# A change to a kernel

A Trainium2 kernel in raw Bass. Each change is traced through the code before it is run; then its result is given, and at the end why.

## The inputs

From the reference program:

~~~python
D_MODEL = 1024
BATCH = 1
SEQ = 512
DEPTH = 2
DEC_BATCH = 8
DEC_SEQ = 8
PAST_LEN = 1024
PAGE_SIZE = 128
N_A = DEPTH // 2
N_B = DEPTH - N_A
A_HEADS = 8
A_DK = 128
A_DV = 128
A_QK = A_HEADS * A_DK
A_VD = A_HEADS * A_DV
QKV_W = 2 * A_QK + A_VD
A_IN = QKV_W + A_VD + 2 * A_HEADS
A_CONV = 4
A_CHUNK = 64
B_HEADS = 8
B_DH = 64
B_VD = 2 * B_DH
B_QD = 2 * B_HEADS * B_DH
B_KVD = B_QD + B_HEADS * B_VD
ROPE_THETA = 10000.0
Q_BLOCK = 128
D_FF = 2816
F_CONV = 3
EPS = 1e-6
kernel_name = 'yoco_gdn_diffattn_convffn_step'
_drawn_inputs = setup_inputs
def setup_inputs(seed: int = 0) -> dict:
    key = jax.random.key(seed)
    ks = iter(jax.random.split(key, 40))
    f32 = jnp.float32
    def nrm(shape, scale):
        return jax.random.normal(next(ks), shape, f32) * scale
    def gain(shape):
        return 1.0 + nrm(shape, 0.02)
    n_pages = PAST_LEN // PAGE_SIZE
    n_used = DEC_BATCH * n_pages
    n_pool = n_used + max(n_used // 4, 1)
    page_table = jax.random.permutation(next(ks), n_pool)[:n_used].reshape(
        DEC_BATCH, n_pages).astype(jnp.int32)
    A = jax.random.uniform(next(ks), (N_A, A_HEADS), f32, 1.0, 16.0)
    dt = jnp.exp(jax.random.uniform(next(ks), (N_A, A_HEADS), f32, math.log(1e-3), math.log(1e-1)))
    return {
        'x_prompt': nrm((BATCH, SEQ, D_MODEL), 1.0),
        'x_sample': nrm((DEC_BATCH, DEC_SEQ, D_MODEL), 1.0),
        'state_delta': nrm((N_A, DEC_BATCH, A_HEADS, A_DK, A_DV), 0.1),
        'state_dconv': nrm((N_A, DEC_BATCH, A_CONV - 1, QKV_W), 1.0),
        'state_fconv': nrm((DEPTH, DEC_BATCH, F_CONV - 1, D_FF), 1.0),
        'cache_k': nrm((n_pool, PAGE_SIZE, 2 * B_HEADS, B_DH), 1.0),
        'cache_v': nrm((n_pool, PAGE_SIZE, B_HEADS, B_VD), 1.0),
        'page_table': page_table,
        'a_norm': gain((N_A, D_MODEL)),
        'a_w_in': nrm((N_A, D_MODEL, A_IN), D_MODEL ** -0.5),
        'a_conv_w': nrm((N_A, A_CONV, QKV_W), A_CONV ** -0.5),
        'a_A_log': jnp.log(A),
        'a_dt_bias': dt + jnp.log(-jnp.expm1(-dt)),
        'a_o_gain': gain((N_A, A_DV)),
        'a_w_out': nrm((N_A, A_VD, D_MODEL), A_VD ** -0.5),
        'kv_norm': gain((D_MODEL,)),
        'w_kv': nrm((D_MODEL, B_KVD), D_MODEL ** -0.5),
        'b_norm': gain((N_B, D_MODEL)),
        'b_w_q': nrm((N_B, D_MODEL, B_QD), D_MODEL ** -0.5),
        'b_lambda': nrm((N_B, 4, B_DH), 0.1),
        'b_subln': gain((N_B, B_VD)),
        'b_w_out': nrm((N_B, B_HEADS * B_VD, D_MODEL), (B_HEADS * B_VD) ** -0.5),
        'f_norm': gain((DEPTH, D_MODEL)),
        'f_w_up': nrm((DEPTH, D_MODEL, 2 * D_FF), D_MODEL ** -0.5),
        'f_conv_w': nrm((DEPTH, F_CONV, D_FF), F_CONV ** -0.5),
        'f_w_down': nrm((DEPTH, D_FF, D_MODEL), D_FF ** -0.5),
        'final_norm': gain((D_MODEL,)),
    }
def setup_inputs(seed=0):
    import zlib
    import numpy as np
    out = dict(_drawn_inputs(seed))
    spreads = {}
    factors = {'a_o_gain': 3.75, 'kv_norm': 2.85, 'b_norm': 5.566, 'b_subln': 6.295, 'final_norm': 2.79}
    for name, (base, spread) in spreads.items():
        noise = np.random.default_rng([zlib.crc32(name.encode()), seed]).standard_normal(out[name].shape)
        drawn = base * np.exp(spread * noise) if base else spread * noise
        out[name] = __import__('jax').numpy.asarray(drawn.astype(out[name].dtype))
    for name, factor in factors.items():
        out[name] = (out[name] * factor).astype(out[name].dtype)
    return out
~~~

## The kernel

This version passes the check below. Parts that the changes do not touch are left out, as marked.

~~~python
from contextlib import ExitStack
import concourse.bass as bass
from concourse import mybir
F32 = mybir.dt.float32
FR = mybir.dt.float32r
I32 = mybir.dt.int32
ALU = mybir.AluOpType
ACT = mybir.ActivationFunctionType
AX = mybir.AxisListType
P = 128
D = 1024
KB = D // P
SEQ = 512
NS = 8
TS = 8
ST = NS * TS
T = SEQ + ST
HALF = T // 2
TD = T + ST
NT = SEQ // P
H = 8
QKV = 3 * H * P
NQ = QKV // P
A_IN = QKV + H * P + 2 * H
CA = 4
CF = 3
FF = 2816
NF = FF // P
PAST = 1024
PAGE = 128
NPG = PAST // PAGE
EPS = 1e-6
LAM_INIT = 0.8 - 0.6 * 0.7408182206817179
SA = CA - 1 + TS
SF = CF - 1 + TS
LA = SEQ + CA - 1 + NS * SA
LF = SEQ + CF - 1 + NS * SF
RA = NS * (CA - 1) + CA
RF = NS * (CF - 1) + CF
TA = (NS + 1) * (CA - 1)
TF = (NS + 1) * (CF - 1)
DELTA_LINKS, DELTA_ACT, DELTA_POOL, PROMPT_LINKS = 28, 8, 8, 20
C_ID, C_ONE, C_PROMPT, C_SAMPLE = 0, 128, 256, 768
C_SAME = 1280
C_SEQ16 = 1408
C_CAUSAL = 1424
C_NEW = 1552
C_COS = 2064
C_SIN = 2384
C_MAP = 2704
C_END = 2706
O_BASE = 16512
O_HT = 0
O_ACC = O_HT + KB * T
O_SQ = O_ACC + T
O_RB = O_SQ + T
O_C = O_RB + T
O_SM = O_C + 2720
O_S = O_SM + 1100
O_NT = O_S + H * P
O_W = O_NT + 2 * KB * TD
O_R = O_W + 12288
END = 53144
def yoco_step(nc, io):
# ... lines 65 to 71 left out
    with ctx:
        placed = {}
        def place(off, n, dtype):
            assert off + n <= END, (off, n)
            before = off % 8
            if (off, n, dtype) not in placed:
                placed[off, n, dtype] = nc.alloc_sbuf_tensor_at(
                    f"{'r' if dtype is FR else 'f'}{off}_{n}", [P, before + n], dtype,
                    offset=O_BASE + 4 * (off - before))
            return placed[off, n, dtype][:, before:before + n]
        pages = nc.alloc_sbuf_tensor_at("pages", [1, NS * NPG], I32, offset=O_BASE + 4 * END)
        PS = ctx.enter_context(nc.psum_tensor("PS", [P, 8, 512], F32))
        def sem(name):
            return ctx.enter_context(nc.semaphore(name))
        def shaped(v, shape):
            if len(shape) == 2:
                v = v.rearrange("p (a b) -> p a b", a=shape[0])
            if len(shape) == 3:
                v = v.rearrange("p (a b c) -> p a b c", a=shape[0], b=shape[1])
            return v
        def size(shape):
            n = 1
            for s in shape:
                n *= s
            return n
        def at(off, *shape):
            n = size(shape)
            return shaped(place(off, n, F32), shape)
        def at_r(off, *shape):
            n = size(shape)
            return shaped(place(off, n, FR), shape)
        def as_f(off, *shape):
            n = size(shape)
            return shaped(place(off, n, FR).bitcast(F32), shape)
# ... lines 106 to 110 left out
        C = at(O_C, C_END)
        ident, ones = C[:, C_ID:C_ID + P], C[:, C_ONE:C_ONE + P]
        S = at(O_S, H, P)
        sm = [O_SM]
        def small(*shape):
            v = at(sm[0], *shape)
            n = 1
            for s in shape:
                n *= s
            sm[0] += n
            assert sm[0] <= O_S
            return v
# ... lines 123 to 166 left out
        X = at(oq, NT + 1, D)
# ... lines 168 to 181 left out
        SS = at(O_NT, 4, 16, P)
# ... lines 183 to 188 left out
        actT = at(o, NF, T); o += NF * T
# ... lines 190 to 194 left out
        dnW = [at(O_W + n * FF, NF, P) for n in range(2)]
# ... lines 196 to 199 left out
        KT = at(o, H, PAST); woutB = Slots(o, 2, P); o += 8192
        QT = at(o, H, T); oh, oh_f = at_r(o, H, T), as_f(o, H, T); o += H * T
        OT = at(o, H, T); ol = at_r(o, H, T)
# ... lines 203 to 211 left out
        QZ = at(o, NT, 2, P); o += 1024
# ... lines 213 to 216 left out
        QD = at(O_NT, 1152)
# ... lines 218 to 228 left out
        ld_dn = [sem(f"ld_dn{n}") for n in range(2)]
        ld_rf = sem("ld_rf")
        PER_WO, PER_UP, PER_DN = 16 * KB // 2, 16 * NF // 2, 16 * KB // 2
# ... lines 232 to 244 left out
        cm_done, cm_evac = sem("cm_done"), sem("cm_evac")
# ... lines 246 to 251 left out
        up_pad, up_conv, up_silu, up_act, up_tail = (sem(n) for n in ("up_pad", "up_conv", "up_silu", "up_act", "up_tail"))
# ... lines 253 to 274 left out
        B_IN, B_WO, B_DN = 0, [32, 48], [40, 56]
        W_IN, W_WO, W_UP, W_KV = 0, [32, 96], [40, 104], 84
        X_A, X_Z, X_F, X_KV, X_O = 0, 8, [16, 40], 24, 32
        def one_of(i, n=1):
            return slice(i * n, (i + 1) * n) if isinstance(i, int) else bass.ds(i * n, n)
        def halves(bank):
            return PS[:, bank:bank + 2, 0:HALF]
        def two(v):
            return v.rearrange("p (a b) -> p a b", a=2)
        def bc(v, n):
            return v.unsqueeze(2).to_broadcast([v.shape[0], v.shape[1], n])
        def bu(v, n):
            return v.unsqueeze(1).to_broadcast([v.shape[0], n, v.shape[1]])
        def u4(v):
            return v.rearrange("p (u c) -> p u c", u=4)
        class Chain:
            def __init__(self, eng, s):
                self.eng, self.s, self.n, self.off = eng, s, 0, 0
            def link(self, ins):
                self.n += 1
                ins.then_inc(self.s, 1)
                self.eng.wait_ge(self.s, self.off + self.n)
            def enter(self, off):
                self.off, self.at = off, self.n
            def leave(self, per, count):
                assert self.n - self.at == per, (self.n - self.at, per)
                self.n, self.off = self.at + per * count, 0
        R_DVE = [1, 3, 4, 5, 6, 7, 8, 9, 10, 11, 12, 14, 16, 17]
        R_ACT = [1, 2, 4, 5, 6, 7, 9, 10, 11, 13, 15]
        R_POOL = [1, 2, 14]
        ROUNDS = 17
        def upto(rounds, r):
            return sum(1 for x in rounds if x <= r)
        def turns(groups):
            if len(groups) == 1:
                return [(r, groups[0]) for r in range(1, ROUNDS + 1)]
            first, second = groups
            order = [(1, first), (1, second), (2, first)]
            for r in range(3, ROUNDS + 1):
                order += [(r, first), (r - 1, second)]
            return order + [(ROUNDS, second)]
# ... lines 316 to 318 left out
        SQK, SQQ, GX = DD, DA, E2T
        R_FREE = 14
        block = ctx.enter_context(nc.Block())
        @block.sync
        def _(sp):
# ... lines 324 to 345 left out
            def first_two(w, slots, sems):
                for n in range(2):
                    sp.dma_start(slots[n], w[:, :, n * P:(n + 1) * P]).then_inc(sems[n], 16)
            def stream(w, slots, sems, iters, done, base, started=False):
                if not started:
                    first_two(w, slots, sems)
                with sp.Fori(1, iters) as i:
                    for n in range(2):
                        sp.wait_ge(done, base + 2 * i + (n - 1))
                        sp.dma_start(slots[n], w[:, :, bass.ds(2 * P * i + n * P, P)]).then_inc(sems[n], 16)
            stream(w_in, inW.raw, ld_in, 16, w_lo, W_IN)
# ... lines 357 to 377 left out
            def ffn(l):
                n = NS * (CF - 1)
                w = f_w_up[l].rearrange("(k p) n -> p k n", p=P)
                sp.wait_ge(cm_done, B_WO[l] + 1)
                for j in range(2):
                    for v in range(2):
                        sp.dma_start(upW.raw[2 * j + v], w[:, :, v * FF + j * P:v * FF + (j + 1) * P]
                                     ).then_inc(ld_up[2 * j + v], 16)
                sp.wait_ge(cm_done, B_WO[l] + 8)
                if l:
                    sp.wait_ge(out_rows, 16 * 4)
# ... lines 389 to 397 left out
                sp.wait_ge(w_lo, W_UP[l] + 2 * NF)
                sp.dma_start(dnW[0], w_down[:, :, 0:P]).then_inc(ld_dn[0], 16)
                sp.wait_ge(up_done, NF * (l + 1))
                sp.dma_start(dnW[1], w_down[:, :, P:2 * P]).then_inc(ld_dn[1], 16)
                stream(w_down, dnW, ld_dn, 4, cm_done, B_DN[l], True)
                if l == 0:
# ... lines 404 to 411 left out
            def out_kv(n):
                c = n % 2
                for t in range(NT + 1):
# ... lines 415 to 424 left out
                    dst = (kd[0].rearrange("t h d -> t (h d)")[t * P:(t + 1) * P, c * 512:(c + 1) * 512] if t < NT
                           else sd.rearrange("s t h d -> (s t) (h d)")[:, c * 512:(c + 1) * 512])
                    sp.dma_start(dst, src).then_inc(s, 16)
            for n in range(2, 12):
                sp.wait_ge(w_lo, W_KV + n - 1)
# ... lines 430 to 437 left out
            def page(cache, ring, s, j, sems, n, free=None, count=None):
                idx = sp.value_load(pages[0:1, n], min_val=0, max_val=cache_k.shape[0] - 1)
                if free is not None:
                    sp.wait_ge(free, count)
                sp.dma_start(ring[:, j, :], cache[bass.ds(idx, 1)].rearrange("a p h d -> p (a h d)")
                             ).then_inc(sems[j], 16)
# ... lines 444 to 447 left out
            def next_k(s, dyn):
                for j in range(NPG):
                    page(cache_k, Kr, s, j, ld_kp, bass.ds(NPG * s + j, 1) if dyn else slice(NPG * s + j, NPG * s + j + 1),
                         k_tr, NPG * s + (j + 1 - NPG))
            def next_v(s, dyn):
                for j in range(NPG):
                    page(cache_v, Vr, s, j, ld_vp, bass.ds(NPG * s + j, 1) if dyn else slice(NPG * s + j, NPG * s + j + 1),
                         d_pv, (NPG + 1) * s + (j + 1 - (NPG + 1)))
            next_k(1, False)
            with sp.Fori(1, NS - 1) as s:
                next_k(s + 1, True)
                next_v(s, True)
            next_v(NS - 1, False)
            sp.wait_ge(k_tr, NPG * NS)
            sp.wait_ge(d_sc, NS)
# ... lines 463 to 474 left out
            sp.wait_ge(out_k[1], 16 * 5)
        @block.tensor
        def _(pe):
            def mm(out, lhsT, rhs, start=True, stop=True):
                return nc.tensor.matmul(out, lhsT, rhs, start=start, stop=stop)
            def tr(out, in_, n=P):
                return nc.tensor.transpose(out, in_, ident[0:n, 0:n])
            pe.wait_ge(ld_c, 16)
            pe.wait_ge(ld_g, 16 * 8)
            for m in range(KB):
                tr(PS[:, 0, 6 * m:6 * m + 6], rowsG[0:6, m * P:(m + 1) * P], 6)
            tr(PS[:, 0, 48:50], rowsH[0:2, 0:P], 2).then_inc(ct_done, 1)
            pe.wait_ge(ld_ra, 32)
            for b in range(NQ):
                last = tr(PS[:, 1 + b // 12, RA * (b % 12):RA * (b % 12 + 1)], rowsI[0:RA, b * P:(b + 1) * P], RA)
            last.then_inc(ct_done, 1)
            pe.wait_ge(ld_x, 32)
            for m in range(KB):
                if m >= 2:
                    pe.wait_ge(h_ready, m - 1)
                b = 3 + 2 * (m % 2)
                for t in range(NT):
                    tr(PS[:, b, t * P:(t + 1) * P], X[:, t, m * P:(m + 1) * P])
                tr(PS[:, b + 1, 0:ST], X[0:ST, NT, m * P:(m + 1) * P], ST).then_inc(xt_done, 1)
            def mm3(out, wh, wl, h, l, start, stop):
                mm(out, wh, h, start, False)
                mm(out, wh, l, False, False)
                return mm(out, wl, h, False, stop)
            def norm(n, bank, whole=True, tokens=None):
                pe.wait_ge(acc_ready, n + 1)
                for h in range(2 if whole else 0):
                    last = mm(PS[:, bank + h, 0:HALF], ones, acc[:, h * HALF:(h + 1) * HALF])
                if tokens is not None:
                    for t in range(NT):
                        mm(PS[:, tokens, t:t + 1], acc[:, t * P:(t + 1) * P], ones[:, 0:1])
                    mm(PS[0:ST, tokens, NT:NT + 1], acc[:, SEQ:T], ones[:, 0:1])
                    last = mm(PS[ST:P, tokens, NT:NT + 1], acc[:, SEQ:T], ones[:, 0:1])
                last.then_inc(nrm_mm, 1)
            def channels3(n2, w, wbase, h, l, base):
                with pe.Fori(0, n2) as i:
                    for n in range(2):
                        pe.wait_ge(w_lo, 2 * i + (wbase + n + 1))
                        pe.wait_ge(cm_evac, base + 2 * i + (n + 1))
                        for f in range(2):
                            c = slice(f * HALF, (f + 1) * HALF)
                            for k in range(KB):
                                last = mm3(PS[:, 2 * n + f, 0:HALF], w.hi[n][:, k, :], w.lo[n][:, k, :],
                                           h[:, k, c], l[:, k, c], k == 0, k == KB - 1)
                        last.then_inc(cm_done, 1)
            def channels(n2, w, wsem, wbase, src, kt, base):
                with pe.Fori(0, n2) as i:
                    for n in range(2):
                        pe.wait_ge(wsem[n], 16 * i + (wbase + 16))
                        pe.wait_ge(cm_evac, base + 2 * i + (n + 1))
                        for h in range(2):
                            for k in range(kt):
                                last = mm(PS[:, 2 * n + h, 0:HALF], w[n][:, k, :],
                                          src[:, k, h * HALF:(h + 1) * HALF], k == 0, k == kt - 1)
                        last.then_inc(cm_done, 1)
            pe.wait_ge(h_ready, KB)
            pe.wait_ge(ct_evac, 2)
            pe.wait_ge(ab_x, 1)
            for h in range(2):
                for k in range(KB):
                    last = mm(PS[0:16, h, 0:HALF], wabg[:, k, :], hT[:, k, h * HALF:(h + 1) * HALF],
                              k == 0, k == KB - 1)
            last.then_inc(ab_mm, 1)
            norm(0, 4, True, 6)
            pe.wait_ge(ab_ev, 1)
            for t in range(NT + 1):
                last = tr(PS[:, 7, 16 * t:16 * t + 16], abT[0:16, t * P:(t + 1) * P], 16)
            last.then_inc(ab_mm, 1)
            pe.wait_ge(xl_ready, X_A + 8)
            channels3(16, inW, W_IN, xh, xl, B_IN)
            pe.wait_ge(tailA_done, 24 + 2)
            pe.wait_ge(cm_evac, B_IN + 32 + 2)
            for b in range(NQ):
                last = tr(PS[0:TA, b // 4, (b % 4) * P:(b % 4 + 1) * P], tailA[:, b, :])
            last.then_inc(tr_done, 1)
            pe.wait_ge(tr_evac, 1)
            def delta(groups, it, sample):
                cp = C_SAMPLE if sample else C_PROMPT
                U = C[:, cp:cp + P]
                last_of = C[:, C_SAME:C_SAME + P] if sample else ones
                def before(g, r):
                    for s, rounds in ((gdv[g], R_DVE), (gac[g], R_ACT)):
                        if r in rounds:
                            pe.wait_ge(s, len(rounds) * it + upto(rounds, r))
                for r, g in turns(groups):
                    G = gA if g == 0 else gB
                    b = [4 * g + n for n in range(4)]
                    if r == 1:
                        pe.wait_ge(stgA[g], 4 * it + 4)
                        pe.wait_ge(stgP[g], 2 * it + 2)
                        pe.wait_ge(o_out[g], it + 1)
                    else:
                        before(g, r - 1)
                    def sl(s, u):
                        return G[:, s, u * P:(u + 1) * P]
                    def bk(n, u):
                        return PS[:, b[n], u * P:(u + 1) * P]
                    gt = (gateS if sample else small_gate(g))
                    if r == 1:
                        for u in range(4):
# ... lines 579 to 640 left out
                    elif r == 13:
                        for u in range(4):
                            last = mm(bk(1, u), sl(DI, u), sl(YY, u))
                    elif r == 14 and not sample:
                        for u in range(4):
                            mm(bk(2, u), sl(KHT, u), S[:, 4 * g + u, :])
# ... lines 647 to 674 left out
            def small_gate(g):
                return gtile[:, 4 * g:4 * g + 4]
            pe.wait_ge(gates, 1)
            with pe.Fori(0, NT) as i:
                gtile = gate[:, bass.ds(i, 1), :].rearrange("p a h -> p (a h)")
                delta((0, 1), i, False)
            turned_prod = S.rearrange("p (u a) n -> p u a n", a=2)
            pe.wait_ge(s_gx, 1)
            pe.wait_ge(gdv[1], NT * len(R_DVE))
            mm(PS[:, 7, 0:64], ones, gx16.rearrange("p a b -> p (a b)")).then_inc(s_dec, 1)
            delta((0,), NT, True)
            for m in range(H):
                pe.wait_ge(hn_sq, m + 1)
                if m >= 2:
                    pe.wait_ge(hn_ln, m - 1)
                for h in range(2):
                    last = mm(PS[:, 2 * (m % 2) + h, 0:HALF], ones, osq[:, m, h * HALF:(h + 1) * HALF])
                last.then_inc(hn_mm, 1)
            for u in range(4):
                pe.wait_ge(s_vexp, u + 1)
                if u:
                    pe.wait_ge(s_upd, u)
                for c in range(4):
                    last = mm(PS[:, 4 + c, :], gA[:, KD, u * P:(u + 1) * P],
                              vexp[:, u, 4 * c:4 * c + 4, :].rearrange("p a n -> p (a n)"))
                last.then_inc(s_upd_mm, 1)
            pe.wait_ge(xl_ready, X_Z + 8)
            channels3(4, woutA, W_WO[0], zh, zl, B_WO[0])
            def ffn(l):
                pe.wait_ge(ld_rf, 32 * (l + 1))
                pe.wait_ge(cm_evac, B_WO[l] + 8 + 2)
                for j in range(NF):
                    last = tr(PS[:, 6, RF * j:RF * (j + 1)], rowsF[0:RF, j * P:(j + 1) * P], RF)
                last.then_inc(ct_done, 1)
                norm(1 + 2 * l, 4)
                pe.wait_ge(xl_ready, X_F[l] + 8)
                pe.wait_ge(ct_evac, 3 + l)
                with pe.Fori(0, NF // 2) as i:
                    for j in range(2):
                        pe.wait_ge(up_act, NF * l + 2 * i + (j + 1))
                        if j:
                            pe.wait_ge(rb_ready, 2 + 2 * l)
                        for v in range(2):
                            pe.wait_ge(w_lo, 4 * i + (W_UP[l] + 2 * j + v + 1))
                            for h in range(2):
                                c = slice(h * HALF, (h + 1) * HALF)
                                for k in range(KB):
                                    last = mm3(PS[:, 4 * j + 2 * v + h, 0:HALF], upW.hi[2 * j + v][:, k, :],
                                               upW.lo[2 * j + v][:, k, :], xh[:, k, c], xl[:, k, c],
                                               k == 0, k == KB - 1)
                        last.then_inc(up_done, 1)
                pe.wait_ge(up_act, NF * (l + 1) + 2)
                channels(4, dnW, ld_dn, PER_DN * l, actT, NF, B_DN[l])
                pe.wait_ge(up_tail, NF * (l + 1) + 2)
                pe.wait_ge(cm_evac, B_DN[l] + 8 + 2)
                for j in range(NF):
                    last = tr(PS[0:TF, 2 + j // 4, (j % 4) * P:(j % 4 + 1) * P], tailF[:, j, :])
                last.then_inc(tr_done, 1)
            ffn(0)
            pe.wait_ge(tr_evac, 2)
            norm(2, 0, False, 7)
            pe.wait_ge(xl_ready, X_KV + 8)
            pe.wait_ge(dup, 2)
            def kv_turn(r):
                rows = P if r % 5 < NT else ST
                pe.wait_ge(rope_done, r + 1)
                if r >= 2:
                    pe.wait_ge(kt_ev, r - 1)
                for q in range(4):
                    last = tr(PS[:, 5 + r % 2, q * P:q * P + rows], tok[r % 2][0:rows, q * P:(q + 1) * P], rows)
                last.then_inc(kt_tr, 1)
            for n in range(6):
                for h in range(2):
                    pe.wait_ge(w_lo, W_KV + 2 * n + h + 1)
                    for t in range(NT + 1):
                        if h == 0 and n in (1, 2):
                            pe.wait_ge(rope_read, 5 * (n - 1) + t + 1)
                        elif h == 0 and n in (3, 4):
                            pe.wait_ge(v_done, 5 * (n - 3) + t + 1)
                        elif h == 0 and n == 5:
                            pe.wait_ge(rope_read, 10 + t + 1)
                        c = slice(t * P, (t + 1) * P)
                        for k in range(KB):
                            last = mm3(PS[:, t, 256 * h:256 * h + 256], xh[:, k, c], xl[:, k, c],
                                       kvW.hi[h][:, k, :], kvW.lo[h][:, k, :], k == 0, k == KB - 1)
                        if h:
                            last.then_inc(kv_mm, 1)
                        elif t == NT:
                            last.then_inc(kv_half, 1)
                        if n in (0, 1, 4, 5) and h and t:
                            kv_turn(5 * (n if n < 2 else n - 2) + t - 1)
                        if n in (1, 2, 5) and h == 0 and t == 0:
                            kv_turn({1: 4, 2: 9, 5: 14}[n])
            kv_turn(19)
            pe.wait_ge(kt_ev, 20)
            pe.wait_ge(v_done, 10)
            def scores(p, qt):
                if qt == 0:
                    pe.wait_ge(pq, 2 * p + 3)
                pe.wait_ge(pex, 4 * p + qt + 3)
                for m in range(2):
                    last = mm(PS[:, 2 * (qt % 2) + m, 0:(qt + 1) * P], QZ[:, qt, m, :],
                              KTp[:, one_of(p), 0:(qt + 1) * P].rearrange("p a n -> p (a n)"))
                last.then_inc(psc, 1)
            def turn_probs(p, qt):
                pe.wait_ge(pam, 4 * p + qt + 5)
                pe.wait_ge(pae, 4 * p + qt + 3)
                for kt in range(qt + 1):
                    last = tr(PS[:, 4 + qt % 2, kt * P:(kt + 1) * P], Am[qt % 2][:, kt * P:(kt + 1) * P])
                last.then_inc(pat, 1)
            def values(p, qt):
                pe.wait_ge(pae, 4 * p + qt + 5)
                pe.wait_ge(poe, 4 * p + qt + 3)
                for kt in range(qt + 1):
                    last = mm(PS[:, 6 + qt % 2, 0:P], ATm[qt % 2][:, kt * P:(kt + 1) * P],
                              Vp[:, kt, one_of(p, P)], kt == 0, kt == qt)
                last.then_inc(ppv, 1)
            def turn(p, qt):
                pe.wait_ge(pov, 4 * p + qt + 1)
                tr(PS[:, 6 + qt % 2, P:2 * P], om[qt % 2]).then_inc(pot, 1)
            def head(p, more):
                for qt in range(NT):
                    turn_probs(p, qt)
                    if qt:
                        turn(p, qt - 1)
                    if qt < 2:
                        scores(p, qt + 2)
                    elif more:
                        scores(p + 1, qt - 2)
                    values(p, qt)
                turn(p, NT - 1)
            scores(0, 0)
            scores(0, 1)
            with pe.Fori(0, H - 1) as p:
                head(p, True)
            head(H - 1, False)
            pe.wait_ge(poe, 4 * H + 4)
            def turn_pages(s, first):
                for j in range(NPG):
                    pe.wait_ge(ld_kp[j], 16 * s + 16)
                    if not (first and j < 2):
                        ev = k_evA if j % 2 == 0 else k_evD
                        pe.wait_ge(ev, 4 * s + j // 2)
                    b = 3 + 2 * (j % 2)
                    for q in range(H):
                        last = tr(PS[:, b + q // 4, (q % 4) * P:(q % 4 + 1) * P], Kr[:, j, q * P:(q + 1) * P])
                    last.then_inc(k_tr, 1)
            def scores(s, between=None):
                pe.wait_ge(d_q, s + 1)
                pe.wait_ge(k_evA, 4 * s + 4)
                pe.wait_ge(k_evD, 4 * s + 4)
                for c in (2, 0, 1):
                    if c == 1 and between is not None:
                        between()
                    for q in range(H):
                        rhs = KT[:, q, c * 512:(c + 1) * 512] if c < 2 else KTn[:, q, :]
                        last = mm(PS[:, c, 0:512 if c < 2 else ST], QD[:, q * P:(q + 1) * P], rhs,
                                  q == 0, q == H - 1)
                last.then_inc(d_sc, 1)
            def select(s):
                pe.wait_ge(d_ov, 2 * s + 2)
                for q in range(H):
                    last = mm(PS[:, 7, TS * q:TS * (q + 1)], Od[:, q * P:(q + 1) * P], sel[:, TS * q:TS * (q + 1)])
                last.then_inc(d_sel, 1)
# ... lines 839 to 892 left out
        def _(dve):
            V = nc.vector
            ch = Chain(dve, dve_ch)
            link = ch.link
            def copy(out, in_):
                return V.tensor_copy(out, in_)
            def tt(out, a, b, op):
                return V.tensor_tensor(out, a, b, op)
# ... lines 901 to 909 left out
            copy(cstA[:, :, :].rearrange("p (a b) c -> p a (b c)", a=2), PS[:, 1:3, 0:12 * RA]).then_inc(ct_evac, 1)
            def low(k, base, n):
                dve.wait_ge(xh_ready, base + k + 1)
                if n is None:
                    tt(xl[:, k, 0:T], hT[:, k, :], xh_f[:, k, 0:T], ALU.subtract).then_inc(xl_ready, 1)
                else:
                    V.scalar_tensor_tensor(xl[:, k, 0:T], hT[:, k, :], gT[:, k, n:n + 1], xh_f[:, k, 0:T],
                                           ALU.mult, ALU.subtract).then_inc(xl_ready, 1)
            def double(base):
                dve.wait_ge(xl_ready, base + 8)
                copy(xl[:, :, T:TD], xl_f[:, :, SEQ:T]).then_inc(dup, 1)
            dve.wait_ge(ld_ab, 16)
# ... lines 922 to 931 left out
            def norm(n, dst, wait_rb):
                dve.wait_ge(rb_ready, wait_rb)
                for k in range(KB):
                    V.scalar_tensor_tensor(dst[:, k, 0:T], hT[:, k, :], gT[:, k, n:n + 1], rb, ALU.mult,
                                           ALU.mult).then_inc(n_ready, 1)
# ... lines 937 to 966 left out
            def pads(pad, b, taps_):
                r = SEQ - HALF
                tt(pad[:, taps_:taps_ + HALF], PS[:, b, 0:HALF], rb[:, 0:HALF], ALU.mult)
                tt(pad[:, taps_ + HALF:taps_ + SEQ], PS[:, b + 1, 0:r], rb[:, HALF:SEQ], ALU.mult)
                return tt(pad[:, SEQ + taps_:SEQ + taps_ + NS * (taps_ + TS)].rearrange(
                    "p (s x) -> p s x", s=NS)[:, :, taps_:taps_ + TS],
                    PS[:, b + 1, r:HALF].rearrange("p (s x) -> p s x", s=NS),
                    rb[:, SEQ:T].rearrange("p (s x) -> p s x", s=NS), ALU.mult)
            with dve.Fori(0, NQ // 2) as i:
                ch.enter(10 * i)
                for n in range(2):
                    pad, cv, tp = padA[n], cvA[n], taps[n]
                    link(copy(tp, cstA[:, bass.ds(2 * i + n, 1), :].rearrange("p a b -> p (a b)")))
                    dve.wait_ge(cm_done, 2 * i + (n + 1))
                    dve.wait_ge(convA, 2 * i + (n + 1))
                    dve.wait_ge(tailA_done, 2 * i + (n + 1))
                    pads(padA[n], 2 * n, CA - 1).then_inc(cm_evac, 1)
                    w = NS * (CA - 1)
                    link(copy(pad[:, SEQ + CA - 1:LA].rearrange("p (s x) -> p s x", s=NS)[:, :, 0:CA - 1],
                              tp[:, 0:w].rearrange("p (s x) -> p s x", s=NS)))
                    dve.wait_ge(cm_evac, 2 * i + (n + 3))
                    dve.wait_ge(siluA, 2 * i + (n + 1))
                    m = LA - CA + 1
# ... lines 990 to 998 left out
            with dve.Fori(0, 4) as i:
                for n in range(2):
                    dve.wait_ge(cm_done, NQ + 2 * i + (n + 1))
                    tt(two(zT[:, bass.ds(2 * i + n, 1), :].rearrange("p a b -> p (a b)")), halves(2 * n),
                       two(rb), ALU.mult).then_inc(cm_evac, 1)
            dve.wait_ge(tr_done, 1)
            copy(rowsA[0:TA, :].rearrange("p (a b) -> p a b", a=6), PS[0:TA, 0:6, :]).then_inc(tr_evac, 1)
            V.memset(S, 0.0).then_inc(s_zero, 1)
            def delta(groups, it, sample):
                for r, g in turns(groups):
                    if r not in R_DVE:
                        continue
                    G = gA if g == 0 else gB
# ... lines 1012 to 1014 left out
                    M = [C[:, cp + P * n:cp + P * (n + 1)] for n in range(4)]
                    bt = betaS if sample else btile[:, 4 * g:4 * g + 4]
                    def G4(s):
                        return u4(G[:, s, :])
                    def act(r_):
                        dve.wait_ge(gac[g], len(R_ACT) * it + upto(R_ACT, r_))
                    def pool(r_):
                        dve.wait_ge(gpl[g], len(R_POOL) * it + upto(R_POOL, r_))
# ... lines 1023 to 1101 left out
            def z_low(m):
                dve.wait_ge(xh_ready, X_Z + m + 1)
                tt(zl[:, m, :], zT[:, m, :], zh_f[:, m, :], ALU.subtract).then_inc(xl_ready, 1)
            def state(u):
                dve.wait_ge(s_upd_mm, u + 1)
                v = SS[:, u].rearrange("p (c a) n -> p c (a n)", c=4)
                tt(v, v, PS[:, 4:8, :], ALU.add).then_inc(s_upd, 1)
# ... lines 1109 to 1119 left out
            def gain_in(n):
                dve.wait_ge(ld_kv[n % 2], 16 * (n // 2 + 1))
                w = kvW.raw[n % 2]
                tt(w, w, bc(gT[:, :, 2 if n < 8 else 3], 256), ALU.mult).then_inc(w_g, 1)
            def residual(base, xbase=None, n=None):
                for m in range(KB):
                    dve.wait_ge(cm_done, base + m + 1)
                    tt(two(hT[:, m, :]), halves(2 * (m % 2)), two(hT[:, m, :]), ALU.add).then_inc(cm_evac, 1)
                    if xbase is not None and m:
                        low(m - 1, xbase, n)
                    if xbase == X_KV and m == KB - 2:
                        gain_in(0)
                        gain_in(1)
                if xbase is not None:
                    low(KB - 1, xbase, n)
            residual(B_WO[0], X_F[0], 1)
            def ffn(l):
# ... lines 1137 to 1144 left out
                with dve.Fori(0, NF // 2) as i:
                    ch.enter(8 * i)
                    for n in range(2):
# ... lines 1148 to 1150 left out
                        dve.wait_ge(up_tail, NF * l + 2 * i + (n + 1))
                        dve.wait_ge(up_act, NF * l + 2 * i + (n + 1))
                        pads(pad, 4 * n, CF - 1).then_inc(up_pad, 1)
                        link(copy(pad[:, SEQ + CF - 1:LF].rearrange("p (s x) -> p s x", s=NS)[:, :, 0:CF - 1],
# ... lines 1155 to 1170 left out
                        tt(blk[:, SEQ:T].rearrange("p (s x) -> p s x", s=NS),
                           cv[:, SEQ + CF - 1:LF].rearrange("p (s x) -> p s x", s=NS)[:, :, 0:TS],
                           v1[:, r:HALF].rearrange("p (s x) -> p s x", s=NS), ALU.mult).then_inc(up_act, 1)
                    ch.leave(8, NF // 2)
                if l == 0:
# ... lines 1176 to 1214 left out
            def soft(p, qt):
                n = (qt + 1) * P
                v = PS[:, 2 * (qt % 2):2 * (qt % 2) + 2, :]
                dve.wait_ge(psc, 4 * p + qt + 5)
                link(tt(v[:, :, n - P:n], v[:, :, n - P:n], bu(C[:, C_CAUSAL:C_CAUSAL + P], 2), ALU.add))
                link(V.tensor_reduce(mx[:, qt, :], v[:, :, 0:n], AX.X, ALU.max))
                V.tensor_scalar(nmx[:, qt, :], mx[:, qt, :], -0.125, None, ALU.mult).then_inc(pmx, 1)
            def mix(p, qt):
                n = (qt + 1) * P
                dve.wait_ge(pex, 4 * p + qt + 5)
                link(V.reciprocal(rl[:, qt, :], lsum[:, qt, :]))
                link(tt(rl[:, qt, 1:2], rl[:, qt, 1:2], nlam, ALU.mult))
                dve.wait_ge(pat, 4 * p + qt + 3)
                link(V.tensor_scalar(Am[qt % 2][:, 0:n], Pm[qt % 2][:, 0, 0:n], rl[:, qt, 0:1], None, ALU.mult))
                V.scalar_tensor_tensor(Am[qt % 2][:, 0:n], Pm[qt % 2][:, 1, 0:n], rl[:, qt, 1:2],
                                       Am[qt % 2][:, 0:n], ALU.mult, ALU.add).then_inc(pam, 1)
            def head_out(p, qt):
                dve.wait_ge(ppv, 4 * p + qt + 5)
                copy(om[qt % 2], PS[:, 6 + qt % 2, 0:P]).then_inc(pov, 1)
            def head_turned(p, qt):
                dve.wait_ge(pot, 4 * p + qt + 1)
                copy(OT[:, one_of(p), qt * P:(qt + 1) * P].rearrange("p a b -> p (a b)"),
                     PS[:, 6 + qt % 2, P:2 * P]).then_inc(poe, 1)
# ... lines 1238 to 1259 left out
            def turned2(s, j):
                dve.wait_ge(k_tr, NPG * s + j + 1)
                b = 3 + 2 * (j % 2)
                copy(KT[:, 0:4, j * PAGE:(j + 1) * PAGE], PS[:, b, :].rearrange("p (q n) -> p q n", q=4))
                copy(KT[:, 4:8, j * PAGE:(j + 1) * PAGE], PS[:, b + 1, :].rearrange("p (q n) -> p q n", q=4)
                     ).then_inc(k_evD, 1)
# ... lines 1266 to 1303 left out
            def o_low(m):
                dve.wait_ge(xh_ready, X_O + m + 1)
                tt(ol[:, m, :], OT[:, m, :], oh_f[:, m, :], ALU.subtract).then_inc(xl_ready, 1)
# ... lines 1307 to 1323 left out
        def _(act):
            A = nc.scalar
            ch = Chain(act, act_ch)
            link = ch.link
            def f(out, in_, func, **kw):
                return A.activation(out, in_, func, **kw)
            def copy(out, in_):
                return A.activation(out, in_, ACT.Copy)
            def norm(n, bank, whole=True, tokens=None):
                act.wait_ge(nrm_mm, n + 1)
                if n == 0:
# ... lines 1335 to 1346 left out
            def high(k, n):
                if n is None:
                    copy(xh[:, k, 0:T], hT[:, k, :]).then_inc(xh_ready, 1)
                else:
                    A.activation(xh[:, k, 0:T], hT[:, k, :], ACT.Copy, scale=gT[:, k, n:n + 1]).then_inc(xh_ready, 1)
            def double(base):
                act.wait_ge(xh_ready, base + 8)
                copy(xh[:, :, T:TD], xh_f[:, :, SEQ:T]).then_inc(dup, 1)
            def weights(w, n):
                copy(w.hi2[n], w.raw2[n]).then_inc(w_hi, 1)
# ... lines 1357 to 1367 left out
            copy(two(abT[0:16, 0:T]), PS[0:16, 0:2, 0:HALF])
            copy(abT[0:16, T:TD], PS[0:16, 1, HALF - ST:HALF]).then_inc(ab_ev, 1)
            norm(0, 4, True, 6)
            act.wait_ge(ab_x, 2)
# ... lines 1372 to 1378 left out
            with act.Fori(0, NQ // 2) as i:
                for n in range(2):
                    act.wait_ge(cm_done, 2 * i + (n + 1))
                    act.wait_ge(ld_in[n], 16 * i + 32)
                    weights(inW, n)
# ... lines 1384 to 1389 left out
            for m in range(H):
                if m < H - 2:
                    act.wait_ge(cm_done, NQ + m + 1)
                    act.wait_ge(ld_in[m % 2], 16 * (NQ // 2 + 1 + m // 2 + 1))
                    weights(inW, m % 2)
                act.wait_ge(cm_evac, NQ + m + 3)
                f(zT[:, m, :], zT[:, m, :], ACT.Silu).then_inc(z_act, 1)
            def delta(groups, it, sample):
                for g in groups:
                    G = gA if g == 0 else gB
                    act.wait_ge(gfree[g], it + 1)
                    for hq, slots in ((0, ((QS, ACT.Copy), (SQQ, ACT.Square))), (H, ((SQK, ACT.Square),)),
                                      (2 * H, ((VS, ACT.Copy),))):
                        for s, fn in slots:
# ... lines 1404 to 1406 left out
                            else:
                                src = qkvT[:, hq + 4 * g:hq + 4 * g + 4, bass.ds(it * P, P)]
                                dst = u4(G[:, s, :])
                            f(dst, src, fn).then_inc(stgA[g], 1)
                for r, g in turns(groups):
                    if r not in R_ACT:
                        continue
                    G = gA if g == 0 else gB
# ... lines 1415 to 1458 left out
            def first_out(l, w):
                for n in range(2):
                    act.wait_ge(ld_wo[n], PER_WO * l + 16)
                    weights(w, n)
# ... lines 1463 to 1475 left out
            def out_product(l, w, wfree):
                if l == 0:
                    act.wait_ge(s_out, 16 * 9)
                for m in range(KB):
                    if m < KB - 2:
                        act.wait_ge(cm_done, B_WO[l] + m + 1)
                        act.wait_ge(ld_wo[m % 2], PER_WO * l + 16 * (m // 2 + 2))
                        weights(w, m % 2)
                    act.wait_ge(cm_evac, B_WO[l] + m + 3)
                    high(m, 1 if l == 0 else 4)
            def ffn(l):
# ... lines 1487 to 1490 left out
                def pair(i, n, more):
                    act.wait_ge(up_done, NF * l + 2 * i + (n + 1))
                    if more:
                        for v in range(2):
                            act.wait_ge(ld_up[2 * n + v], 16 * i + (PER_UP * l + 32))
                            weights(upW, 2 * n + v)
                    act.wait_ge(up_conv, NF * l + 2 * i + (n + 1))
                    m = LF - CF + 1
                    f(cvF[n][:, 0:m], cvF[n][:, 0:m], ACT.Silu).then_inc(up_silu, 1)
# ... lines 1500 to 1504 left out
                if l == 0:
                    for m in range(KB):
                        act.wait_ge(cm_evac, B_DN[l] + m + 3)
                        high(m, None)
                    double(X_KV)
            out_product(0, woutA, None)
            ffn(0)
            def turned(r):
                t, c = r % 5, (r // 5) % 2
                dst = KTp if r < 10 else QT
                act.wait_ge(kt_tr, r + 1)
                src = PS[:, 5 + r % 2, :].rearrange("p (q n) -> p q n", q=4)
                if t < NT:
                    copy(dst[:, 4 * c:4 * c + 4, t * P:(t + 1) * P], src).then_inc(kt_ev, 1)
                elif r < 10:
                    copy(KTn[:, 4 * c:4 * c + 4, :], src[:, :, 0:ST]).then_inc(kt_ev, 1)
                else:
                    copy(QT[:, 4 * c:4 * c + 4, SEQ:T], src[:, :, 0:ST]).then_inc(kt_ev, 1)
            def half(n):
                act.wait_ge(w_g, n + 1)
                weights(kvW, n % 2)
# ... lines 1526 to 1549 left out
            def ex(p, qt):
                n = (qt + 1) * P
                act.wait_ge(pmx, 4 * p + qt + 1)
                act.wait_ge(pam, 4 * p + qt + 3)
                for m in range(2):
                    last = f(Pm[qt % 2][:, m, 0:n], PS[:, 2 * (qt % 2) + m, 0:n], ACT.Exp, bias=nmx[:, qt, m:m + 1],
                             scale=0.125, accum_out=lsum[:, qt, m:m + 1])
                last.then_inc(pex, 1)
            def at_(p, qt):
                n = (qt + 1) * P
                act.wait_ge(pat, 4 * p + qt + 5)
                act.wait_ge(ppv, 4 * p + qt + 3)
                copy(ATm[qt % 2][:, 0:n], PS[:, 4 + qt % 2, 0:n]).then_inc(pae, 1)
            def head(p, more):
                at_(p, 0)
                ex(p, 2)
                at_(p, 1)
                ex(p, 3)
                at_(p, 2)
                if more:
                    ex(p + 1, 0)
                at_(p, 3)
                if more:
                    ex(p + 1, 1)
# ... lines 1574 to 1578 left out
            def turned2(s, j):
                act.wait_ge(k_tr, NPG * s + j + 1)
                b = 3 + 2 * (j % 2)
                copy(KT[:, 0:4, j * PAGE:(j + 1) * PAGE], PS[:, b, :].rearrange("p (q n) -> p q n", q=4))
                copy(KT[:, 4:8, j * PAGE:(j + 1) * PAGE], PS[:, b + 1, :].rearrange("p (q n) -> p q n", q=4)
                     ).then_inc(k_evA, 1)
# ... lines 1585 to 1619 left out
        def _(pool):
            G_ = nc.gpsimd
            ch = Chain(pool, pool_ch)
            link = ch.link
            def copy(out, in_):
                return G_.tensor_copy(out, in_)
            def mul(out, a, b):
                return G_.tensor_tensor(out, a, b, ALU.mult)
            def take_wait():
                link(mul(tick, eps, eps))
            def squares(n, loop, ready, base):
                pool.wait_ge(ready, base + 1)
                link(G_.memset(acc, 0.0))
                if not loop:
                    for m in range(KB):
                        pool.wait_ge(ready, base + m + 1)
                        link(mul(sq, hT[:, m, :], hT[:, m, :]))
                        link(G_.tensor_tensor(acc, acc, sq, ALU.add))
                else:
                    with pool.Fori(0, KB) as m:
                        ch.enter(3 * m)
                        pool.wait_ge(ready, base + 1 + m)
                        take_wait()
                        v = hT[:, bass.ds(m, 1), :].rearrange("p a b -> p (a b)")
# ... lines 1644 to 1647 left out
            def low(w, n, idx):
                pool.wait_ge(w_hi, idx + 1)
                G_.tensor_tensor(w.lo2[n], w.raw2[n], w.hi_f[n], ALU.subtract).then_inc(w_lo, 1)
            def out_product(l, w):
                for m in range(KB):
                    if m < KB - 2:
                        low(w, m % 2, W_WO[l] + m + 2)
                    pool.wait_ge(cm_evac, B_WO[l] + m + 3)
                    if m == 0:
                        link(G_.memset(acc, 0.0))
                    link(mul(sq, hT[:, m, :], hT[:, m, :]))
                    link(G_.tensor_tensor(acc, acc, sq, ALU.add))
                pool.sem_inc(acc_ready, 1)
# ... lines 1661 to 1669 left out
            with pool.Fori(0, NQ // 2) as i:
                ch.enter(2 * i)
                for n in range(2):
                    pool.wait_ge(w_hi, 2 * i + (n + 3))
                    G_.tensor_tensor(inW.lo2[n], inW.raw2[n], inW.hi_f[n], ALU.subtract).then_inc(w_lo, 1)
                    pool.wait_ge(cm_evac, 2 * i + (n + 3))
                    take_wait()
                    dst = tailA[:, bass.ds(2 * i + n, 1), :].rearrange("p a b -> p (a b)")
# ... lines 1678 to 1684 left out
            def delta(groups, it, sample):
                cp = C_SAMPLE if sample else C_PROMPT
                M = [C[:, cp + P * n:cp + P * (n + 1)] for n in range(4)]
                for g in groups:
                    G = gA if g == 0 else gB
# ... lines 1690 to 1695 left out
                    for s, hq in ((KS, H),):
# ... lines 1697 to 1699 left out
                        else:
                            src = qkvT[:, hq + 4 * g:hq + 4 * g + 4, bass.ds(it * P, P)]
                            dst = u4(G[:, s, :])
                        copy(dst, src).then_inc(stgP[g], 1)
                    mul(u4(G[:, GX, :]), bu(M[0], 4), bc(gt, P)).then_inc(stgP[g], 1)
                for r in R_POOL:
                    for g in groups:
                        G = gA if g == 0 else gB
                        (gc, ge, ssl, rr, nbe, rqs, rqe) = gs[g]
                        bt = betaS if sample else bst[g]
                        def G4(s):
                            return u4(G[:, s, :])
# ... lines 1712 to 1734 left out
            pool.wait_ge(s_zero, 1)
            pool.wait_ge(cm_evac, B_IN + 34)
            pool.wait_ge(out_rows, 32)
            for g in range(2):
# ... lines 1739 to 1803 left out
            def place(s, dyn):
                for m in range(2):
                    r = slice(64 * m, 64 * m + 64)
                    src = QT[r, :, bass.ds(SEQ + TS * s, TS)] if dyn else QT[r, :, SEQ + TS * s:SEQ + TS * (s + 1)]
                    ins = copy(QD[r, :].rearrange("p (q x) -> p q x", x=144)[:, :, 8 * m:8 * m + 8], src)
                ins.then_inc(d_q, 1)
# ... lines 1810 to 1826 left out
    def put(at, *masks):
        for n, m in enumerate(masks):
            c[:, at + n * P:at + (n + 1) * P] = m
# ... lines 1830 to 1851 left out
_INS = ["x_prompt", "x_sample", "state_delta", "state_dconv", "state_fconv", "cache_k", "cache_v", "page_table",
        "a_norm", "a_w_in", "a_conv_w", "a_A_log", "a_dt_bias", "a_o_gain", "a_w_out", "kv_norm", "w_kv", "b_norm",
        "b_w_q", "b_lambda", "b_subln", "b_w_out", "f_norm", "f_w_up", "f_conv_w", "f_w_down", "final_norm"]
_OUTS = [(1, SEQ, D), (NS, TS, D), (1, 1, H, P, P), (1, 1, CA - 1, QKV), (2, 1, CF - 1, FF), (1, SEQ, 2 * H, 64),
         (1, SEQ, H, P), (1, NS, H, P, P), (1, NS, CA - 1, QKV), (2, NS, CF - 1, FF), (NS, TS, 2 * H, 64),
         (NS, TS, H, P)]
def kernel(**inputs):
# ... lines 1859 to 1863 left out
    def give(name, a):
        arrays[name] = a
        args.append(nc.dram_tensor(name, a.shape, mybir.dt.from_np(a.dtype), kind="ExternalInput").ap())
# ... lines 1867 to 1869 left out
    for n, shape in enumerate(_OUTS):
        args.append(nc.dram_tensor(f"out_{n}", shape, F32, kind="ExternalOutput").ap())
# ... lines 1872 to 1875 left out
~~~

## The check

Each version is built for the chip and then run in the instruction-level simulator with its race detector on. The run must end, and the outputs must be finite and agree with the reference within bounds. A version can fail by a data race, a semaphore race, a deadlock, NaN or inf, wrong values, a read of memory that it has not written, or a refusal by the build. The simulator fills memory that was never written with NaN and refuses most reads of bytes that still belong to an earlier tile.

## Change 1, to the kernel above

~~~diff
--- before.py
+++ after.py
@@ -521,16 +521,23 @@
                                 last = mm3(PS[:, 2 * n + f, 0:HALF], w.hi[n][:, k, :], w.lo[n][:, k, :],
                                            h[:, k, c], l[:, k, c], k == 0, k == KB - 1)
                         last.then_inc(cm_done, 1)
-            def channels(n2, w, wsem, wbase, src, kt, base):
-                with pe.Fori(0, n2) as i:
-                    for n in range(2):
-                        pe.wait_ge(wsem[n], 16 * i + (wbase + 16))
-                        pe.wait_ge(cm_evac, base + 2 * i + (n + 1))
+            def down(l):
+                def block(i, n, first=False):
+                    pe.wait_ge(ld_dn[n], 16 * i + (PER_DN * l + 16))
+                    pe.wait_ge(cm_evac, B_DN[l] + 2 * i + (n + 1))
+                    for late in range(2):
+                        if late and first:
+                            pe.wait_ge(up_act, NF * (l + 1) + 2)
                         for h in range(2):
-                            for k in range(kt):
-                                last = mm(PS[:, 2 * n + h, 0:HALF], w[n][:, k, :],
-                                          src[:, k, h * HALF:(h + 1) * HALF], k == 0, k == kt - 1)
-                        last.then_inc(cm_done, 1)
+                            for k in (range(NF - 2, NF) if late else range(NF - 2)):
+                                last = mm(PS[:, 2 * n + h, 0:HALF], dnW[n][:, k, :],
+                                          actT[:, k, h * HALF:(h + 1) * HALF], k == 0, k == NF - 1)
+                    last.then_inc(cm_done, 1)
+                block(0, 0, True)
+                block(0, 1)
+                with pe.Fori(1, KB // 2) as i:
+                    block(i, 0)
+                    block(i, 1)
             pe.wait_ge(h_ready, KB)
             pe.wait_ge(ct_evac, 2)
             pe.wait_ge(ab_x, 1)
@@ -723,8 +730,8 @@
                                                upW.lo[2 * j + v][:, k, :], xh[:, k, c], xl[:, k, c],
                                                k == 0, k == KB - 1)
                         last.then_inc(up_done, 1)
-                pe.wait_ge(up_act, NF * (l + 1) + 2)
-                channels(4, dnW, ld_dn, PER_DN * l, actT, NF, B_DN[l])
+                pe.wait_ge(up_act, NF * (l + 1))
+                down(l)
                 pe.wait_ge(up_tail, NF * (l + 1) + 2)
                 pe.wait_ge(cm_evac, B_DN[l] + 8 + 2)
                 for j in range(NF):
~~~

### Trace

1. The diff, hunk by hunk.
 - Hunk 1 removes `channels` and adds `down(l)`. It touches `ld_dn`, `cm_evac`, `cm_done`, `up_act`, `dnW`, `actT` and PSUM banks `2*n+h` (0 to 3). The 22 k-steps are split into 0..19 and 20..21. Blocks (0,0) and (0,1) are peeled, and the loop runs i = 1..3.
 - Hunk 2 lowers the wait before the product from `NF*(l+1)+2` to `NF*(l+1)` on `up_act`, and calls `down(l)`.

2. Names and Python scope. The inner `def block` is local to `down`, so the `block` of `nc.Block()` used by later decorators is untouched. `PER_DN`, `B_DN`, `dnW` and `actT` are all defined before the tensor program. The other printed product, `channels3`, does not use `channels`, and the one printed call of `channels` is replaced. This closes.

3. Counts of `down`. PER_DN = 16*4 = 64.
 - Block (0,0) at l=0 waits `ld_dn[0] >= 16`; block (0,1) waits `ld_dn[1] >= 16`.
 - i=1 waits 32, i=2 waits 48 and i=3 waits 64. At l=1 these become 80 up to 128.
 - `cm_done` rises by one per block, 2 + 6 = 8 in all, as `stream(w_down, dnW, ld_dn, 4, cm_done, B_DN[l], True)` and `residual` expect. SP refills slot n at `base + 2*i + (n-1)`: at i=1, n=0 that is base+1, which block (0,0) posts after its late part. No slot is overwritten early, and no wait lacks an increment.

4. Accumulation. For block (0,0), bank 0 receives k 0..19, then bank 1 receives k 0..19, then each receives k 20 and 21. Start is set only at k=0 and stop only at k=21. By the Trainium skill's page on PSUM, the first matmul of a group clears the bits of its own 2 KiB bank; the two open groups lie in different banks, so neither clears the other. The sum has 22 terms in the same k order. Values close.

5. Meaning of `up_act`. Up block J = 2i+j waits `up_act >= NF*l + J + 1` and reuses the banks of block J-2. DVE posts once per block, and the final wait in the passing code is `NF*(l+1)+2`. The first DVE pads of n=0 and n=1 wait for 1 and 2. Both the reachable final count and the reuse rule fit a starting value of 2. So `up_act >= NF*l + 22` means that blocks 0..19 have written `actT`.

6. Is `actT` read too soon? The early part reads k in `range(NF - 2)`, 0..19, covered by 22. The late part of block (0,0) waits `NF*(l+1)+2`, which covers 20 and 21. Block (0,1) and the loop follow on the same queue, so all their reads come after it. The SBUF side is ordered.

7. Who still holds the PSUM banks? Up block J writes banks `4*j + 2*v + h`.
 - J=20 (i=10, j=0) writes banks 0, 1 (v=0) and 2, 3 (v=1).
 - J=21 writes banks 4 to 7.
 - DVE reads J=20 by `pads(pad, 4 * n, CF - 1)` with n=0: `PS[:, b, 0:HALF]` and `PS[:, b + 1, ...]`, b=0, so banks 0 and 1.
 - Block (0,0) of `down` writes `PS[:, 2 * n + h, 0:HALF]`, banks 0 and 1 at columns 0..287, the same bytes, with start set at k=0.
 Banks 2 and 3 go to block (0,1), which comes after the full `up_act` wait, so only banks 0 and 1 are open to question.

8. Does any PE wait before that first write imply the pads of J=20?
 - `pe.wait_ge(up_act, NF * (l + 1))` is 22 at l=0. J=21 already waited for `NF*l + 2*10 + 2` = 22, so this line adds nothing. The 22 comes from DVE's product for J=19, which DVE issues before the pads of J=20: in iteration i=9, while the pads belong to i=10. This holds however the hidden DVE lines arrange the two n inside one iteration.
 - `pe.wait_ge(cm_evac, B_DN[l] + 1)` is 41 at l=0. The in-product gave 32 and the out-product 8, and with the starting 2 the value stands at 42. In `ffn`, pads post `up_pad`, not `cm_evac`. At l=1 it is 57 against 58. It is met before the up blocks begin.
 - `pe.wait_ge(ld_dn[0], 16)` follows SP's `sp.wait_ge(w_lo, W_UP[l] + 2 * NF)`. The last low halves belong to J=21. ACT makes their high halves in `pair` of J=19, after `up_done` reaches 20, before `up_conv` of that block, and Pool subtracts. None of the printed lines in this path waits for J=20's pads.
 Pool's ffn body and a few SP and ACT lines are left out. The printed in-product pattern on Pool does the low half for block J+2 before it waits for block J's evacuation, and nothing printed suggests a wait on the later pads of block 20.

9. Does J=21 itself delay PE past the pads? Its 96 matmuls take time, and DVE may well read banks 0 and 1 meanwhile. That is timing, not an order. J=21's waits are `up_act` 22, `rb_ready` and `w_lo` 43 and 44, none from DVE's pads of J=20. `up_tail` is waited for only after `down`. In the passing code the wait for `NF*(l+1)+2` was the line that put DVE's last products, and so the earlier pads, before bank 0's next write. The edit moves it behind 40 matmuls into banks 0 and 1.

10. Severity. The Trainium skill's PSUM page states that a TensorE write and a VectorE read in one bank and quadrant must be kept apart by a semaphore. The pair DVE read of banks 0 and 1 for J=20 and PE write for k=0..19 has no such edge, at l=0 and again at l=1.

11. Rest of the change. Moving block (0,0) up touches no other buffer: `dnW[0]` is covered by its load wait, `dnW[1]` by its own, and the tail transposes into banks 2 to 7 remain behind `up_tail` and `cm_evac`. No deadlock: the late wait depends on DVE, ACT and Pool for J=20 and 21, and none of the printed lines there needs `cm_done` of the down product.

12. Weighing. Counts, operands, sums and names hold. One fault remains: the unordered PSUM access on banks 0 and 1 between block 20's pads and the early down matmuls. A race detector that goes by semaphore order should report it; an escape would need a hidden wait in the weight path. The forecast is a data race.

Verdict before the run: it fails with a data race (chance of passing: 12 in 100).

### Result

The version failed with a data race.

~~~text
PsumBankConflict: PSUM bank conflict (core 0): PE WRITE(PS) and the earlier DVE READ(PS) both use PSUM bank 0, partitions 0-31, and nothing orders them: the earlier instruction is DVE instruction #857 and engine PE is only synchronized with DVE instructions through #855.
Prior Instruction I-6494 : DVE TensorTensor wait:S[up_act]>=R[DVE_tmp_6489] out=[dt.float32@f46380_594_153_set+6:[[598, 128], [1, 288]]] in=[dt.float32@PS_set:[[4096, 128], [1, 288]], dt.float32@f5760_576_56_set:[[576, 128], [1, 288]]] op=AluOpType.mult 
Current Instruction I-2735 :  PE Matmult wait:S[cm_evac]>=41 out=[dt.float32@PS_set:[[4096, 128], [1, 288]]] in=[dt.float32@f33708_12672_152_set+4:[[12676, 128], [1, 288]], dt.float32@f21420_2816_160_set+4:[[2820, 128], [1, 128]]] start_tensor_calc=True stop_tensor_calc=False tile_size=(128, 128) tile_position=(0, 0) 
~~~

## Trying a fix

Steps 7 and 8 found this fault: the DVE instruction #857, with `rb` as second input, is block 20's first pad, reading bank 0. The PE matmul is block (0,0) at k=0; its `cm_evac` wait of 41 was long met. The repair must order `up_pad` before it, for both layers.

~~~diff
--- before.py
+++ after.py
@@ -732,4 +732,5 @@
                         last.then_inc(up_done, 1)
                 pe.wait_ge(up_act, NF * (l + 1))
+                pe.wait_ge(up_pad, NF * (l + 1) - 1)
                 down(l)
                 pe.wait_ge(up_tail, NF * (l + 1) + 2)
~~~

The third pad operation of each up block posts `up_pad`, so 21 at l=0 and 43 at l=1 place all reads of banks 0 and 1 for block 20 before the early matmuls. The pads of block 20 need nothing from `down`, so no cycle arises. The later increment comes from DVE after the counted ones. The main risk is a left-out start value: `up_pad` likely starts at zero. A left-out reader of banks 0 or 1 is the other. Chance of passing: 88 in 100.

The patched version passed the check.

The run confirms that the added `up_pad` wait ends the reported race and deadlocks nothing; the patched version was not run on a chip. The patch cures the fault: the early matmuls now follow the last pad of block 20. The try assumed a start of zero for `up_pad` and no later reader of banks 0 and 1 in the left-out DVE lines; the printed lines show neither, and the run met no race over either. It gives up only a start before those pads. The early part still need not wait for `up_act` of blocks 20 and 21.

## Why change 1 failed

The rule that decides, from the Trainium skill's PSUM page, is that order is owed per bank and quadrant, so a count that proves operand rows ready need not free a bank. Before the change, `NF * (l + 1) + 2` stood ahead of the whole product.

On a chip an overlap would raise `PSUM_COLLISION` or corrupt the read. Whether it happens there depends on timing; not run.

The trace in hindsight. The first forecast was right, by the right cause; steps 7 and 8 decided it.

Step 9 is false in one pair of counts: "`w_lo` 43 and 44" leaves out `W_UP[l]`; at l=0 with i=10, j=1 the waits are for 83 and 84. The conclusion does not depend on it.

Steps 8 and 11 rested on partly left-out `ffn` lines of Pool, ACT and SP. The first result settles the doubt about a hidden wait in the weight path for the reported pair. The same race at l=1, and at bank 1, is likely and not named by the message. The patched version's wait covers both layers and both banks, and its run reported nothing further.

To carry over. When a wait before a matmul group is lowered so that part of the group starts early, check it both for the operand rows being read and for the last access, read or write, that another engine makes to the same quadrants of each PSUM bank being written.
